# A change to a kernel

A Trainium2 kernel in Tile. Each change is traced through the code before it is run; then its result is given, and at the end why.

## The inputs

From the reference program:

~~~python
D_MODEL = 1024
BATCH = 1
SEQ = 512
DEPTH = 1
DEC_BATCH = 1
DEC_SEQ = 1024
PAST_LEN = 128
GRID_W = 64
NA_HEADS = 8
NA_HEAD_DIM = D_MODEL // 16
NA_WIDTH = NA_HEADS * NA_HEAD_DIM
NA_KH_MAX = 8
NA_KW = 16
GLA_HEADS = 4
GLA_KEY_WIDTH = D_MODEL // 4
GLA_VAL_WIDTH = D_MODEL // 2
GLA_DK = GLA_KEY_WIDTH // GLA_HEADS
GLA_DV = GLA_VAL_WIDTH // GLA_HEADS
GLA_GATE_RANK = 16
GLA_GATE_NORMALIZER = 16.0
GLA_CHUNK = 16
D_FF = 4 * D_MODEL
RMS_EPS = 1e-6
IN_WIDTHS = (NA_WIDTH, NA_WIDTH, NA_WIDTH, GLA_KEY_WIDTH, GLA_KEY_WIDTH, GLA_VAL_WIDTH, GLA_VAL_WIDTH, GLA_GATE_RANK, GLA_GATE_RANK, D_MODEL, D_MODEL)
D_IN = sum(IN_WIDTHS)
kernel_name = 'hybrid_na_gla_encoder'
_first_inputs = setup_inputs
_narrow_inputs = setup_inputs
~~~

The reference program's inputs, by name, type and shape:

~~~text
x_prompt: float32 [1, 512, 1024]
x_sample: float32 [1, 1024, 1024]
norm_mix_g: float32 [1, 1024]
w_in: float32 [1, 1024, 5152]
b_in: float32 [1, 5152]
na_rpb: float32 [1, 8, 15, 31]
gk_fwd_w: float32 [1, 16, 256]
gk_fwd_b: float32 [1, 256]
gk_bwd_w: float32 [1, 16, 256]
gk_bwd_b: float32 [1, 256]
gla_norm_g: float32 [1, 128]
w_br_na: float32 [1, 512, 1024]
w_br_gla: float32 [1, 512, 1024]
w_out: float32 [1, 1024, 1024]
norm_mlp_g: float32 [1, 1024]
w_up: float32 [1, 1024, 4096]
w_down: float32 [1, 4096, 1024]
norm_final_g: float32 [1024]
~~~

## The kernel

This version passes the check below. Parts that the changes do not touch are left out, as marked.

~~~python
from contextlib import ExitStack
import numpy as np
import concourse.bass as bass
import concourse.tile as tile
from concourse import mybir
from concourse._compat import with_exitstack
F32 = mybir.dt.float32
F32R = mybir.dt.float32r
U8 = mybir.dt.uint8
AF = mybir.ActivationFunctionType
ALU = mybir.AluOpType
PSUM = bass.MemoryType.PSUM
DRAM = bass.MemoryType.DRAM
NT = 1536
# ... lines 15 to 21 left out
class Ring:
    def __init__(self, nc, raw, rawtag, nraw, pool, tag, nslots, items):
        self.nc, self.raw, self.pool, self.items = nc, raw, pool, items
        self.rawtag, self.tag, self.nraw, self.nslots = rawtag, tag, nraw, nslots
        self.loaded, self.parts = [], []
    def load(self):
        i = len(self.loaded)
        t = self.raw.tile([128, 1024], F32, tag=self.rawtag, bufs=self.nraw, name=f"{self.tag}r{i}")
        self.nc.sync.dma_start(t, self.items[i])
        self.loaded.append(t)
    def split(self):
        i = len(self.parts)
        t = self.loaded[i]
        hi = self.pool.tile([128, 1024], F32R, tag=self.tag + "h", bufs=self.nslots, name=f"{self.tag}h{i}")
        lo = self.pool.tile([128, 1024], F32R, tag=self.tag + "l", bufs=self.nslots, name=f"{self.tag}l{i}")
        self.nc.scalar.activation(hi, t, AF.Copy)
        self.nc.vector.tensor_tensor(lo, t, hi.bitcast(F32), op=ALU.subtract)
        self.parts.append((hi, lo))
    def fill(self, live):
        n = len(self.items)
        while True:
            if len(self.loaded) < n and len(self.loaded) - len(self.parts) < self.nraw:
                self.load()
            elif len(self.parts) < len(self.loaded) and len(self.parts) - live < self.nslots:
                self.split()
            else:
                return
    def step(self, live):
        if len(self.parts) < min(len(self.items), live + self.nslots):
            if len(self.loaded) == len(self.parts):
                self.load()
            self.split()
            if len(self.loaded) < len(self.items):
                self.load()
    def get(self, i):
        return self.parts[i]
@with_exitstack
def tile_trunk(ctx: ExitStack, tc: tile.TileContext, d: dict, y: bass.AP):
    nc = tc.nc
    V, A, G, T, SP = nc.vector, nc.scalar, nc.gpsimd, nc.tensor, nc.sync
    dr = ctx.enter_context(tc.tile_pool(name="dr", bufs=1, space=DRAM))
# ... lines 63 to 73 left out
    h_d = dr.tile([NT, 1024], F32, name="h_d")
    t_d = dr.tile([32, 128, 1024], F32, name="t_d")
    def right(name, bufs=1):
        es = ExitStack()
        return es, es.enter_context(tc.tile_pool(name=name, bufs=bufs, side="right"))
    cst = ctx.enter_context(tc.tile_pool(name="cst", bufs=1))
    rnge = ExitStack()
    raw = rnge.enter_context(tc.tile_pool(name="raw", bufs=1))
    rngp = rnge.enter_context(tc.tile_pool(name="rng", bufs=1))
    banks = {}
    def psum_pool(name, **bufs):
        es = ExitStack()
        banks["pool"] = es.enter_context(tc.tile_pool(name=name, bufs=1, space=PSUM))
        banks["bufs"] = bufs
        return es
    uid = [0]
    def ps(tag):
        uid[0] += 1
        return banks["pool"].tile([128, 512], F32, tag=tag, bufs=banks["bufs"][tag], name=f"ps{tag}{uid[0]}")
    ST = {"q0": 0, "q1": 1, "k0": 2, "k1": 3}
    items, where = [], {}
    def add(name, *aps):
        where[name] = len(items)
        items.extend(aps)
    def add_mv(b):
        add(f"mv{b}", d["wmv"][2 * b], d["wmv"][2 * b + 1])
    for n in ("q0", "k0", "q1"):
        add(n, d["wst"][ST[n]])
    add_mv(4)
    add("k1", d["wst"][3])
    add_mv(1)
    add_mv(5)
    add_mv(2)
    add_mv(3)
    for i in range(8):
        add(f"na{i}", d["wst"][4 + i])
    for i in range(16):
        add(f"gate{i}", d["wst"][12 + i])
# ... lines 112 to 121 stand in the diff
        V.tensor_tensor(lo, src, hi.bitcast(F32), op=ALU.subtract)
    ident = cst.tile([128, 128], F32, name="ident")
    nhalf = cst.tile([128, 4], F32, name="nhalf")
    V.memset(nhalf, -0.5)
    one = cst.tile([128, 1], F32, name="one")
    V.memset(one, 1.0)
    epst = cst.tile([128, 1], F32, name="epst")
    V.memset(epst, EPS)
    def rstd_of(ss, n):
        w = ss.shape[1]
        A.activation(ss, ss, AF.Identity, scale=1.0 / n, bias=epst)
        G.tensor_tensor(ss, ss, nhalf[:, :w], op=ALU.pow)
    def norm_a(src, pool, tag, bufs):
        uid[0] += 1
        xn = pool.tile([128, 1024], F32, tag=tag, bufs=bufs, name=f"xn{uid[0]}")
        ss = pool.tile([128, 1], F32, tag="ss", bufs=4, name=f"ss{uid[0]}")
        A.activation(xn, src, AF.Square, accum_out=ss)
        rstd_of(ss, 1024)
        return xn, ss
    def norm_b(src, gb, xs):
        xn, ss = xs
        V.scalar_tensor_tensor(out=xn, in0=src, scalar=ss, in1=gb, op0=ALU.mult, op1=ALU.mult)
        return xn
    def transp_tile(xn, hi, lo, tag):
        for half in range(2):
            pt = ps(tag)
            for k in range(4):
                T.transpose(pt[:, k * 128:(k + 1) * 128], xn[:, (half * 4 + k) * 128:(half * 4 + k + 1) * 128], ident)
            p3 = pt.rearrange("p (k t) -> p k t", k=4)
            h = hi[:, half * 4:half * 4 + 4]
            A.activation(h, p3, AF.Copy)
            V.tensor_tensor(lo[:, half * 4:half * 4 + 4], p3, h.bitcast(F32), op=ALU.subtract)
# ... lines 154 to 163 left out
    def dense_cm(wname, seg, evac):
        s, si = SEGS[seg]
        wi = where[wname]
        def mm():
            if seg == 0:
                ring.fill(wi)
            hi, lo = ring.get(wi)
            p = ps("d")
            xh, xl = u_hi[s], u_lo[s]
            sl = slice(si * 512, si * 512 + 512)
            for k in range(8):
                wh, wl = hi[:, k * 128:(k + 1) * 128], lo[:, k * 128:(k + 1) * 128]
                T.matmul(p, wh, xh[:, k, sl], start=(k == 0), stop=False)
                T.matmul(p, wh, xl[:, k, sl], start=False, stop=False)
# ... lines 178 to 190 left out
    def tm_half(p, b, i, half):
        hi, lo = ring.get(where[f"mv{b}"] + half)
        for kk in range(4):
            k = half * 4 + kk
            xh, xl = tok_ap(u_hi, k, i), tok_ap(u_lo, k, i)
            wh, wl = hi[:, kk * 256:(kk + 1) * 256], lo[:, kk * 256:(kk + 1) * 256]
# ... lines 197 to 200 left out
    def dense_tm(b, i, evac):
        wi = where[f"mv{b}"]
# ... lines 203 to 221 left out
    def out_cm(dst, cb, row, scale=False):
# ... lines 223 to 231 left out
    def out_na(dst, cb, pair, isq):
        def evac(p, seg):
# ... lines 234 to 243 left out
            hi = stg2.tile([128, n, 8, w], F32R, tag="svr", bufs=1, name=f"nh{uid[0]}")
            lo = stg2.tile([128, n, 8, w], F32R, tag="svl", bufs=1, name=f"nl{uid[0]}")
# ... lines 246 to 279 left out
    def run_dense(units, side=None, period=5.2):
# ... lines 281 to 307 left out
        hi = p0.tile([128, 1152], F32R, tag="v0h", bufs=2, name=f"v0h{half}")
        lo = p0.tile([128, 1152], F32R, tag="v0l", bufs=2, name=f"v0l{half}")
# ... lines 310 to 357 left out
        xn = {}
# ... lines 359 to 411 left out
    for _ in ns:
# ... lines 413 to 457 left out
    for _ in gsd:
# ... lines 459 to 466 left out
        def load(i):
            pair, s, si = segs[i]
            n = SEQ_LEN[s] // 128
            w = f"{pair}{s}{si}"
            t0 = SEQ_OFF[s] + si * 512
            r = slice(pair * 128, pair * 128 + 128)
            q = gl.tile([128, 512], F32, tag="q", bufs=2, name=f"q{w}")
            k = gl.tile([128, 512], F32, tag="k", bufs=2, name=f"k{w}")
            Y = gl.tile([128, 1024], F32, tag="Y", bufs=2, name=f"Y{w}")
            SP.dma_start(q, glaq_d[r, t0:t0 + 512])
            SP.dma_start(k, glak_d[r, t0:t0 + 512])
            SP.dma_start(Y[:, :512], la_d[2 + pair][:, t0:t0 + 512])
            SP.dma_start(Y[:, 512:], la_d[pair][:, t0:t0 + 512])
            return q, k, Y
# ... lines 481 to 495 left out
        A.activation(two, ident, AF.Copy, scale=0.0, bias=2.0)
# ... lines 497 to 691 left out
    for n_, dst, cb in (("k1", glak_d, 3),):
# ... lines 693 to 704 left out
    for _ in gs:
        pass
    flush()
    for _ in gs:
# ... lines 709 to 714 left out
    ks, qh, ql, vs = {}, {}, {}, {}
    pt = {}
    for hf in range(2):
# ... lines 718 to 728 left out
        for dct, nm in ((ks, "ks"), (qh, "qh"), (ql, "ql")):
            dct[s] = na.tile([128, n], F32, tag=f"{nm}{s}", name=f"{nm}{s}{h}")
        SP.dma_start(ks[s], nk_d[s][h].rearrange("t d n -> (t d) n"))
        for part, dct in enumerate((qh, ql)):
# ... lines 733 to 755 left out
    def subs(s, it):
# ... lines 757 to 767 left out
        for j in PITEM[it]:
# ... lines 769 to 772 left out
            out.append(dict(q=j * 128, k=(g0, ng, 0, 64), win=tl[:, o:o + ng * 64].rearrange("p (g w) -> p g w", g=ng),
                            bias=btile[s, j].rearrange("p (g w) -> p g w", g=ng),
# ... lines 775 to 778 left out
    def st_a(s, h, it):
        x = Item()
        x.s, x.h, x.it, x.u = s, h, it, f"{s}{h}{it}"
        x.ks, x.qf = ks[s].bitcast(F32R).rearrange("p (g y) -> p g y", g=8), [qh[s].bitcast(F32R), ql[s].bitcast(F32R)]
        x.subs = subs(s, it)
        for b in x.subs:
            p = ps("a")
            g0, ng, o, w = b["k"]
            kk = x.ks[:, g0:g0 + ng, o:o + w]
# ... lines 788 to 802 left out
    def st_c(x):
# ... lines 804 to 809 left out
        hi = na.tile([128, 1024], F32R, tag="pth", bufs=2, name=f"pth{x.u}")
        lo = na.tile([128, 1024], F32R, tag="ptl", bufs=2, name=f"ptl{x.u}")
        for b0 in range(0, len(seq), 4):
            part = seq[b0:b0 + 4]
# ... lines 814 to 816 left out
            wd = len(part) * 128
            sl = slice(b0 * 128, b0 * 128 + wd)
            A.activation(hi[:, sl], p[:, :wd], AF.Copy)
            V.tensor_tensor(lo[:, sl], p[:, :wd], hi[:, sl].bitcast(F32), op=ALU.subtract)
        x.hi, x.lo, x.seq = hi, lo, seq
# ... lines 822 to 832 left out
        for i, (sl, g, o, wd) in enumerate(mv):
# ... lines 834 to 836 left out
    def st_e(x, p, oT):
# ... lines 838 to 840 left out
        if x.s == "S":
            o4 = oT.rearrange("p (r j c) -> p j r c", r=16, j=4, c=16)[:, x.it]
            V.tensor_tensor(o4, p[0:64, :256].rearrange("p (r c) -> p r c", r=16), t.rearrange("p (r c) -> p r c", r=16), op=ALU.add)
        else:
            o4 = oT[:, :512].rearrange("p (r j c) -> p j r c", r=8, j=4, c=16)[:, 0::3] if x.it == 0 else oT[:, :512].rearrange("p (r j c) -> p j r c", r=8, j=4, c=16)[:, 1:3]
            V.tensor_tensor(o4, p[0:64, :256].rearrange("p (j r c) -> p j r c", j=2, r=8), t.rearrange("p (j r c) -> p j r c", j=2, r=8), op=ALU.add)
    def na_all():
# ... lines 848 to 858 left out
        for i in range(len(work) + 3):
            if q3 is not None:
# ... lines 861 to 866 left out
            if q2 is not None:
# ... lines 868 to 874 left out
            if q1 is not None:
# ... lines 876 to 878 left out
            if cur is not None:
# ... lines 880 to 887 left out
                    na_load_v("P", h)
            yield 1
    nag = na_all()
    run_dense(gates[NG:45], nag, 3.47)
    for _ in nag:
        pass
    for _ in nag:
# ... lines 895 to 907 stand in the diff
        def load(e):
# ... lines 909 to 938 stand in the diff
        pass
    flush()
    for _ in pr:
        pass
    xre.close()
# ... lines 944 to 962 stand in the diff
        for b in range(2):
            t = p2.tile([128, GT], F32, tag=("ra", "rb")[b], bufs=3, name=f"sg{g}{i}{b}")
            SP.dma_start(t, gate_d[b * 1024 + i * 128:b * 1024 + (i + 1) * 128, g * GT:(g + 1) * GT])
            sgs[i].append(t)
# ... lines 967 to 974 stand in the diff
        a11, a21, a12, a22 = re[:, :384], re[:, 384:], ro[:, :384], ro[:, 384:]
        s1, s2, s3, s4 = s12[:, :384], s12[:, 384:], s34[:, :384], s34[:, 384:]
        V.tensor_tensor(s1, a21, a22, op=ALU.add)
        V.tensor_tensor(s2, s1, a11, op=ALU.subtract)
        V.tensor_tensor(s3, a11, a21, op=ALU.subtract)
# ... lines 980 to 1006 stand in the diff
        (i, _, _), kh = steps[s]
        j = kh * 8 + jj
# ... lines 1009 to 1066 stand in the diff
                    cs = slice(c * 512, c * 512 + 512) if last else slice(0, 1024)
                    V.scalar_tensor_tensor(out=x[:, cs], in0=h[:, cs], scalar=ss, in1=gf[0][:, cs], op0=ALU.mult, op1=ALU.mult)
# ... lines 1069 to 1076 stand in the diff
            if u < 6 or u in range(8, 20, 2):
                r, x = (0, u) if u < 6 else (1, u // 2 - 4)
                row = x // 3 * GT + r * 384 + x % 3 * 128
                ht = D2[0].tile([128, 1024], F32, name=f"hb{r}{x}")
# ... lines 1081 to 1087 stand in the diff
            s2, t2 = divmod(u + 2, 6)
            if 1 <= t2 < 5:
                for jj in (2 * t2 - 2, 2 * t2 - 1):
                    b_load(s2 + 1, jj)
            ah, al = Ahl.pop(u)
            p = acc[t]
            for jj in range(8):
                bh, bl = Bhl[s, jj]
                T.matmul(p, ah[:, jj], bh, start=(new and jj == 0), stop=False, skip_group_check=True)
                T.matmul(p, ah[:, jj], bl, start=False, stop=False, skip_group_check=True)
                T.matmul(p, al[:, jj], bh, start=False, stop=(kh == 1 and jj == 7), skip_group_check=True)
            a_prep(u + 2)
            if 1 <= t < 5:
                b_prep(s + 1, 2 * t - 2)
                b_prep(s + 1, 2 * t - 1)
            while fo:
                fo.pop()()
            if kh == 1:
                h = hb[rh][t][:, chh * 512:chh * 512 + 512]
                V.tensor_tensor(h, p, h, op=ALU.add)
# ... lines 1108 to 1117 stand in the diff
            while so:
                SP.dma_start(*so.pop(0))
        while fo:
# ... lines 1121 to 1275 stand in the diff
    d = {}
    c = np.ascontiguousarray
    d["x"] = np.concatenate([np.asarray(x_prompt)[0], np.asarray(x_sample)[0]], 0)
    w, b = np.asarray(w_in)[0], np.asarray(b_in)[0]
    naq, nak, nav, gq, gk, gv, gg, lr, gates = 0, 512, 1024, 1536, 1792, 2048, 2560, 3072, 3104
    ar = np.arange(128)
    cols = [gq + ar, gq + 128 + ar, gk + ar, gk + 128 + ar]
    for i in range(4):
# ... lines 1284 to 1286 left out
    def stat(m):
        return m.reshape(-1, 128, m.shape[1]).transpose(1, 0, 2).reshape(128, -1)
    d["wst"] = c(np.stack([stat(w[:, i]) for i in cols]))
    d["bcol"] = c(np.stack([b[i] for i in cols], 1))
    mv = [gv, gv + 256, nav, nav + 256, gg, gg + 256]
    d["wmv"] = c(np.stack([stat(w[h * 512:(h + 1) * 512, m:m + 256]) for m in mv for h in range(2)]))
    v0 = np.concatenate([w[:, gv:gv + 256], w[:, lr:lr + 32]], 1)
    d["wv0"] = c(np.stack([stat(v0[h * 512:(h + 1) * 512]) for h in range(2)]))
    d["lrb"] = c(np.broadcast_to(b[lr:lr + 32], (128, 32)))
    d["brow"] = c(np.stack([np.broadcast_to(b[m:m + 256], (128, 256)) for m in mv]))
# ... lines 1297 to 1303 stand in the diff
    gkm = np.zeros((32, 512), f)
    gkm[:16, :256] = np.asarray(gk_fwd_w)[0]
    gkm[16:, 256:] = np.asarray(gk_bwd_w)[0]
    d["gkw"] = c(np.tile(gkm, (4, 1)))
    gkb = np.concatenate([np.asarray(gk_fwd_b)[0], np.asarray(gk_bwd_b)[0]])
    d["gkb"] = c(gkb.reshape(4, 128).T)
    for n, a in (("gmix", np.asarray(norm_mix_g)[0]), ("gmlp", np.asarray(norm_mlp_g)[0]), ("gfin", np.asarray(norm_final_g))):
        d[n] = c(np.broadcast_to(a, (128, 1024)))
    d["gng"] = c(np.broadcast_to(np.asarray(gla_norm_g)[0], (128, 128)))
    d["ident"] = np.eye(128, dtype=f)
    m = np.zeros((128, 5, 128), f)
    jj, ii = np.meshgrid(ar, ar, indexing="ij")
    for l in range(5):
        m[:, l] = ((jj >> (l + 1)) == (ii >> (l + 1))) & ((jj >> l) != (ii >> l))
# ... lines 1318 to 1320 left out
def _na_bias(rpb):
    tabs = []
    def tab(rows, qr0, j, kr0, nkr):
# ... lines 1324 to 1334 left out
        return np.where(ok[None], rpb[:, dr, dc], np.float32(NEG))
    for j in range(4):
        tabs.append(tab(16, 0, j, 0, 11))
        tabs.append(tab(16, 8, j, 4, 12))
    for j in range(4):
        tabs.append(tab(8, 0, j, 0, 8))
    return np.ascontiguousarray(np.concatenate(tabs, 2).astype(np.float32))
def kernel(**inputs):
# ... lines 1343 to 1347 left out
    for name, a in data.items():
        a = np.ascontiguousarray(a)
        arrays[f"in_{name}_dram"] = a
        aps[name] = nc.dram_tensor(f"in_{name}_dram", a.shape, mybir.dt.from_np(a.dtype), kind="ExternalInput").ap()
# ... lines 1352 to 1358 left out
~~~

## The check

Each version is built for the chip and then run in the instruction-level simulator with its race detector on. The run must end, and the outputs must be finite and agree with the reference within bounds. A version can fail by a data race, a semaphore race, a deadlock, NaN or inf, wrong values, a read of memory that it has not written, or a refusal by the build. The simulator fills memory that was never written with NaN and refuses most reads of bytes that still belong to an earlier tile. Tile gives a tile its slot at its first write; tiles of one tag take their slots in the order in which the code first writes them, while other ready work may be reordered; a deadlock over slots is found when the kernel is built.

## Change 1, to the kernel above

~~~diff
--- before.py
+++ after.py
@@ -112,10 +112,7 @@
     for g in range(2):
         for i in range(8):
             add(f"br{g}.{i}", d["wbr"][i])
-        for i in range(3):
-            add(f"out{g}.{i}", d["wout"][2 * i], d["wout"][2 * i + 1])
-        for i in range(32):
-            add(f"up{g}.{i}", d["wup"][i])
+        add(f"out{g}", *[d["wout"][i] for i in range(8)])
     ring = Ring(nc, raw, "wraw", 2, rngp, "w", 3, items)
     def split_act(hi, lo, src):
         A.activation(hi, src, AF.Copy)
@@ -895,13 +892,16 @@
         pass
     nae.close()
     GT = 768
-    axe, ax = right("ax")
-    x_, h_ = {}, {}
-    def big(pool, tag, nm):
-        return [pool.tile([128, 8, GT], F32R, tag=tag, bufs=2, name=f"{nm}{c}") for c in "hl"]
-    def prep_side(g, pool, tag, xrp, xtag, nb, ahead):
+    Re, R = right("R")
+    x_, m_, h_, st_, c_ = {}, {}, {}, {}, {}
+    def b24(shape, dt, nm):
+        return R.tile([128] + shape, dt, tag="b24", bufs=2, name=nm)
+    def q12(shape, nm):
+        return p2.tile([128] + shape, F32R, tag="q12", bufs=8, name=nm)
+    def halves(nm):
+        return [[q12([4, GT], f"{nm}{c}{e}") for e in range(2)] for c in "hl"]
+    def prep_side(g, xrp, xtag, nb, wd):
         base = g * GT
-        x_[g] = big(pool, tag, f"x{g}")
         xh, xl = x_[g]
         todo = [("g", i) for i in range(6)] + [("n", i) for i in range(8)]
         ld = {}
@@ -909,30 +909,32 @@
             if e >= len(todo):
                 return
             kind, i = todo[e]
-            t = xrp.tile([128, 512 if g == 0 else 1024], F32, tag=xtag, bufs=nb, name=f"xr{g}{e}")[:, :512]
+            t = xrp.tile([128, wd], F32, tag=xtag, bufs=nb, name=f"xr{g}{e}")[:, :512]
             if kind == "n":
                 SP.dma_start(t[:, :384], nao_d[i // 2 * 128:(i // 2 + 1) * 128, base + i % 2 * 384:base + i % 2 * 384 + 384])
             else:
                 SP.dma_start(t, go_d[base + i * 128:base + (i + 1) * 128])
             ld[e] = t
-        for e in range(ahead):
+        for e in range(nb):
             load(e)
         yield 1
         for e, (kind, i) in enumerate(todo):
             t = ld.pop(e)
             if kind == "n":
                 sl = slice(i % 2 * 384, i % 2 * 384 + 384)
-                split_act(xh[:, i // 2, sl], xl[:, i // 2, sl], t[:, :384])
+                split_act(xh[0][:, i // 2, sl], xl[0][:, i // 2, sl], t[:, :384])
             else:
                 p = ps("b")
                 for k in range(4):
                     T.transpose(p[:, k * 128:(k + 1) * 128], t[:, k * 128:(k + 1) * 128], ident)
                 sl = slice(i * 128, (i + 1) * 128)
-                split_act(xh[:, 4:8, sl], xl[:, 4:8, sl], p.rearrange("p (k t) -> p k t", k=4))
-            load(e + ahead)
+                split_act(xh[1][:, :, sl], xl[1][:, :, sl], p.rearrange("p (k t) -> p k t", k=4))
+            load(e + nb)
             yield 1
+    x0 = [b24([8, GT], F32R, f"x0{c}") for c in "hl"]
+    x_[0] = [[t[:, 0:4], t[:, 4:8]] for t in x0]
     xre, xr = right("xr")
-    pr = prep_side(0, ax, "actA", xr, "xr", 6, 6)
+    pr = prep_side(0, xr, "xr", 4, 512)
     next(pr)
     run_dense(gates[45:], pr, 1.0)
     for _ in pr:
@@ -944,19 +946,8 @@
     ph1.close()
     p2e = ExitStack()
     p2 = p2e.enter_context(tc.tile_pool(name="p2", bufs=1))
-    wde, wd = right("wd")
-    dn = Ring(nc, wd, "draw", 1, wd, "dn", 2, [a for _ in range(2) for a in [d["wout"][6], d["wout"][7]]])
-    dn.load()
-    def load_h(g):
-        h_[g] = []
-        for t in range(6):
-            x = p2.tile([128, 1024], F32, tag=f"h{t}", name=f"h{g}{t}")
-            SP.dma_start(x, d["x"][g * GT + t * 128:g * GT + (t + 1) * 128])
-            h_[g].append(x)
-    def load_g(pool, nm, g):
-        t = pool.tile([128, 1024], F32, tag="gn", name=f"{nm}{g}")
-        SP.dma_start(t, d[nm])
-        return t
+    def tmp(nm):
+        return R.tile([128, 1024], F32, tag="tmp", bufs=2, name=nm)
     sgs = {}
     def sg_load(g, i):
         sgs[i] = []
@@ -967,8 +958,157 @@
     def sg_act(i):
         for t in sgs[i]:
             A.activation(t, t, AF.Sigmoid)
+    def br(g, hook):
+        m_[g] = halves(f"m{g}")
+        mh, ml = m_[g]
+        xh, xl = x_[g]
+        late = []
+        for i in range(8):
+            wi = where[f"br{g}.{i}"]
+            ring.fill(wi)
+            if i + 2 < 8:
+                sg_load(g, i + 2)
+            if i + 1 < 8:
+                sg_act(i + 1)
+            sg = sgs.pop(i)
+            wh, wl = ring.get(wi)
+            for hf in range(2):
+                sl = slice(hf * 384, hf * 384 + 384)
+                for b in (1, 0):
+                    p = ps(("da", "cb")[hf][b])
+                    for k in range(4):
+                        e = b * 4 + k
+                        es = slice(e * 128, e * 128 + 128)
+                        T.matmul(p[:, :384], wh[:, es], xh[b][:, k, sl], start=(k == 0), stop=False)
+                        T.matmul(p[:, :384], wh[:, es], xl[b][:, k, sl], start=False, stop=False)
+                        T.matmul(p[:, :384], wl[:, es], xh[b][:, k, sl], start=False, stop=(k == 3))
+                    if hf and not b and i == 6:
+                        ring.fill(wi + 1)
+                    V.tensor_tensor(sg[b][:, sl], p[:, :384], sg[b][:, sl], op=ALU.mult)
+                V.tensor_tensor(sg[0][:, sl], sg[0][:, sl], sg[1][:, sl], op=ALU.add)
+                mo = mh[i // 4][:, i % 4, sl]
+                A.activation(mo, sg[0][:, sl], AF.Copy)
+                if late:
+                    late.pop()()
+                late.append(lambda o=ml[i // 4][:, i % 4, sl], a=sg[0][:, sl], b=mo: V.tensor_tensor(o, a, b.bitcast(F32), op=ALU.subtract))
+                if i == 7:
+                    late.pop()()
+            hook(i)
+    ssa, ssb = {}, {}
+    def load_h(g):
+        h_[g] = b24([6, 1024], F32, f"h{g}")
+        for t in range(6):
+            SP.dma_start(h_[g][:, t], d["x"][g * GT + t * 128:g * GT + (t + 1) * 128])
+    def square(g, t, half):
+        s = p2.tile([128, 1], F32, name=f"ss{g}{t}{half}")
+        A.activation(ps("d"), h_[g][:, t, half * 512:half * 512 + 512], AF.Square, accum_out=s)
+        if half == 0:
+            A.activation(s, s, AF.Identity, scale=1.0 / 1024, bias=epst)
+            ssa[g, t] = s
+        else:
+            A.activation(s, s, AF.Identity, scale=1.0 / 1024, bias=ssa[g, t])
+            G.tensor_tensor(s, s, nhalf[:, :1], op=ALU.pow)
+            ssb[g, t] = s
+    def norm_h(g, t):
+        h = h_[g][:, t]
+        V.scalar_tensor_tensor(out=h, in0=h, scalar=ssb[g, t], in1=gm, op0=ALU.mult, op1=ALU.mult)
+    def trans_h(g, t):
+        for half in range(2):
+            pt = ps("d")
+            for k in range(4):
+                T.transpose(pt[:, k * 128:(k + 1) * 128], h_[g][:, t, (half * 4 + k) * 128:(half * 4 + k + 1) * 128], ident)
+            A.activation(st_[g][:, t // 3 * 2 + half, :, t % 3 * 128:t % 3 * 128 + 128], pt.rearrange("p (k t) -> p k t", k=4), AF.Copy)
+    def h_out(g, t):
+        SP.dma_start(h_d[g * GT + t * 128:g * GT + (t + 1) * 128], h_[g][:, t])
+    def wout(g, hook):
+        mh, ml = m_[g]
+        for n in range(2):
+            for kq in range(4):
+                wi = where[f"out{g}"] + n * 4 + kq
+                ring.fill(wi)
+                if kq == 0:
+                    acc = [ps("aabbcc"[t]) for t in range(6)]
+                wh, wl = ring.get(wi)
+                for t in range(6):
+                    sl = slice(t * 128, t * 128 + 128)
+                    for kk in range(2):
+                        k = kq * 2 + kk
+                        es = slice(kk * 512, kk * 512 + 512)
+                        a, b = mh[k // 4][:, k % 4, sl], ml[k // 4][:, k % 4, sl]
+                        T.matmul(acc[t], a, wh[:, es], start=(k == 0), stop=False, skip_group_check=True)
+                        T.matmul(acc[t], a, wl[:, es], start=False, stop=False, skip_group_check=True)
+                        T.matmul(acc[t], b, wh[:, es], start=False, stop=(k == 7), skip_group_check=True)
+                    if kq == 3:
+                        hs = h_[g][:, t, n * 512:n * 512 + 512]
+                        V.tensor_tensor(hs, acc[t], hs, op=ALU.add)
+                hook(n * 4 + kq)
     LEFT = ("11", "12", "22", "s1", "s2", "s3", "s4")
     Ad = {(i, kh, g): dr.tile([3, 128, 8, 128], F32, name=f"ad{i}{kh}{g}") for i in LEFT for kh in range(2) for g in range(2)}
+    def t_load(j, x=None):
+        if x is None:
+            x = [tmp(f"tq{j}{e}") for e in range(2)]
+        for e in range(2):
+            SP.dma_start(x[e], d["wdn"][2 * j + e])
+        return x
+    def t_sums(j, x):
+        b11, b12, b21, b22 = x[0][:, :512], x[0][:, 512:], x[1][:, :512], x[1][:, 512:]
+        V.tensor_tensor(b11, b12, b11, op=ALU.subtract)
+        V.tensor_tensor(b12, b22, b12, op=ALU.subtract)
+        V.tensor_tensor(b22, b22, b11, op=ALU.subtract)
+        V.tensor_tensor(b21, b21, b22, op=ALU.subtract)
+        for e in range(2):
+            SP.dma_start(t_d[2 * j + e], x[e])
+    tq = {}
+    BANK = (0, 1, 0, 2, 0, 1, 0)
+    def part(g, i, src, e):
+        if e == 0:
+            c_[g, i] = q12([2, 4, 384], f"c{g}{i}")
+        c, ks = c_[g, i], slice(2 * e, 2 * e + 2)
+        A.activation(c[:, 0, ks], src, AF.Copy)
+        V.tensor_tensor(c[:, 1, ks], src, c[:, 0, ks].bitcast(F32), op=ALU.subtract)
+    def factors(g, s1, s4):
+        q = [[st_[g][:, x, 2 * e:2 * e + 2] for e in range(2)] for x in range(4)]
+        sub = lambda o, a, b: V.tensor_tensor(o, a, b, op=ALU.subtract)
+        out = {}
+        for e in range(2):
+            out["p1", e] = lambda e=e: part(g, 0, q[0][e], e)
+            out["s1", e] = lambda e=e: V.tensor_tensor(s1[e], q[2][e], q[3][e], op=ALU.add)
+            out["p5", e] = lambda e=e: part(g, 1, s1[e], e)
+            out["s3", e] = lambda e=e: sub(q[2][e], q[0][e], q[2][e])
+            out["s2", e] = lambda e=e: sub(q[0][e], s1[e], q[0][e])
+            out["p6", e] = lambda e=e: part(g, 2, q[0][e], e)
+            out["p2", e] = lambda e=e: part(g, 3, q[1][e], e)
+            out["s4", e] = lambda e=e: sub(s4[e] if s4 else q[1][e], q[1][e], q[0][e])
+            out["p7", e] = lambda e=e: part(g, 4, q[2][e], e)
+            out["p3", e] = lambda e=e: part(g, 5, s4[e] if s4 else q[1][e], e)
+            out["p4", e] = lambda e=e: part(g, 6, q[3][e], e)
+        return out
+    uraw, uhl, utile = {}, {}, [None]
+    def u_load(p, es=(0, 1)):
+        if p < 32:
+            for e in es:
+                x = raw.tile([128, 1024], F32, tag="wraw", bufs=2, name=f"ux{p}{e}") if p % 2 == 0 else tmp(f"ux{p}{e}")
+                SP.dma_start(x, d["wup"][p % 16 * 2 + e])
+                uraw.setdefault(p, []).append(x)
+    def u_prep(n):
+        if n >= 224:
+            return
+        p, i = divmod(n, 7)
+        x = uraw[p]
+        b11, b21, b12, b22 = x[0][:, :512], x[0][:, 512:], x[1][:, :512], x[1][:, 512:]
+        src = (b11, b11, b11, b21, b12, b22, b21)[i]
+        op = {1: (b11, b12, b11), 2: (b11, b22, b11), 4: (b12, b22, b12), 6: (b21, b21, b11)}.get(i)
+        if op:
+            V.tensor_tensor(*op, op=ALU.subtract)
+        if n % 2 == 0:
+            utile[0] = [rngp.tile([128, 1024], F32R, tag=f"w{c}", bufs=3, name=f"uw{c}{n}") for c in "hl"]
+        sl = slice(n % 2 * 512, n % 2 * 512 + 512)
+        hi, lo = utile[0][0][:, sl], utile[0][1][:, sl]
+        split_act(hi, lo, src)
+        uhl[n] = hi, lo
+        if i == 6:
+            uraw.pop(p)
+            u_load(p + 2)
     def left_factors(g, j, re, ro):
         s12 = p2.tile([128, GT], F32, tag="ra", bufs=3, name=f"s12{g}{j}")
         s34 = p2.tile([128, GT], F32, tag="rb", bufs=3, name=f"s34{g}{j}")
@@ -980,27 +1120,85 @@
         V.tensor_tensor(s4, a12, s2, op=ALU.subtract)
         for i, x in zip(LEFT, (a11, a12, a22, s1, s2, s3, s4)):
             SP.dma_start(Ad[i, j // 8, g][:, :, j % 8].rearrange("t p c -> p t c"), x.rearrange("p (t c) -> p t c", t=3))
+    def up_all(side):
+        tail = [None]
+        for n in range(224):
+            p, i = divmod(n, 7)
+            g, j = divmod(p, 16)
+            if i == 0:
+                bank = {}
+                sc = p2.tile([128, GT], F32, tag="ra", bufs=3, name=f"sc{p}")
+                sd = p2.tile([128, GT], F32, tag="rb", bufs=3, name=f"sd{p}")
+            b = BANK[i]
+            new = b not in bank
+            if new:
+                bank[b] = ps("abc"[b])[:, :384]
+            wh, wl = uhl.pop(n)
+            c = c_[g, i]
+            for k in range(4):
+                es = slice(k * 128, k * 128 + 128)
+                T.matmul(bank[b], wh[:, es], c[:, 0, k], start=(new and k == 0), stop=False, skip_group_check=True)
+                T.matmul(bank[b], wh[:, es], c[:, 1, k], start=False, stop=False, skip_group_check=True)
+                T.matmul(bank[b], wl[:, es], c[:, 0, k], start=False, stop=(k == 3), skip_group_check=True)
+            if i == 0 and tail[0]:
+                tail[0]()
+            elif i == 1:
+                A.activation(sc[:, :384], bank[0], AF.Copy)
+            elif i == 2:
+                A.activation(sc[:, 384:], bank[1], AF.Copy)
+            elif i == 3:
+                A.activation(sd[:, :384], bank[0], AF.Copy)
+            elif i == 4:
+                re = p2.tile([128, GT], F32, tag="ra", bufs=3, name=f"re{p}")
+                ro = p2.tile([128, GT], F32, tag="rb", bufs=3, name=f"ro{p}")
+                V.tensor_tensor(re[:, :384], bank[2], sc[:, :384], op=ALU.add)
+                A.activation(re[:, :384], re[:, :384], AF.Relu)
+                A.activation(re[:, :384], re[:, :384], AF.Square)
+            elif i == 5:
+                V.tensor_tensor(ro[:, 384:], bank[0], sc[:, 384:], op=ALU.add)
+            elif i == 6:
+                V.tensor_tensor(ro[:, :384], bank[1], sd[:, :384], op=ALU.add)
+                A.activation(ro, ro, AF.Relu)
+                A.activation(ro, ro, AF.Square)
+                def end(g=g, j=j, re=re, ro=ro, x=bank[0]):
+                    A.activation(re[:, 384:], x, AF.Relu)
+                    A.activation(re[:, 384:], re[:, 384:], AF.Square)
+                    left_factors(g, j, re, ro)
+                tail[0] = end
+            u_prep(n + 4)
+            for f in side.get(n, ()):
+                f()
+        tail[0]()
     PROD = [("11", 0, (0, 0)), ("s2", 0, (0, 1)), ("s3", 0, (1, 1)), ("22", 0, (1, 0)), ("s1", 1, (1, 1)), ("s4", 1, (0, 1)), ("12", 2, (0, 0))]
     RIGHT = {"11": "11", "s2": "t2", "s3": "t3", "22": "t4", "s1": "t1", "s4": "22", "12": "21"}
     steps = [(x, kh) for x in PROD for kh in range(2)]
     units = [(s, t) for s in range(14) for t in range(6)]
-    D1, D2 = [None], [None]
-    Araw, Ahl, Bhl = {}, {}, {}
+    D2, D3, dt = [None], [None], {}
+    Araw, Ahl, Bhl, Braw = {}, {}, {}, {}
+    def dt_tile(e):
+        dt[e] = b24([6144], F32R, f"dt{e}")
     def a_load(u):
         if u < len(units):
             s, t = units[u]
             (i, _, _), kh = steps[s]
-            x = D1[0].tile([128, 8, 128], F32R, tag="al", bufs=4, name=f"al{u}")
-            SP.dma_start(x.bitcast(F32), Ad[i, kh, t // 3][t % 3])
+            if u < 2:
+                x = dt["raw"][:, u * 1024:u * 1024 + 1024].rearrange("p (k c) -> p k c", k=8)
+            else:
+                x = D2[0].tile([128, 8, 128], F32R, tag="al", bufs=4, name=f"al{u}").bitcast(F32)
+            SP.dma_start(x, Ad[i, kh, t // 3][t % 3])
             Araw[u] = x
     def a_prep(u):
         if u < len(units):
-            lo = Araw.pop(u)
-            hi = D1[0].tile([128, 8, 128], F32R, tag="ah", bufs=4, name=f"ah{u}")
-            A.activation(hi, lo.bitcast(F32), AF.Copy)
-            V.tensor_tensor(lo, lo.bitcast(F32), hi.bitcast(F32), op=ALU.subtract)
+            x = Araw.pop(u)
+            if u < 2:
+                hi, lo = [dt[1][:, o:o + 1024].rearrange("p (k c) -> p k c", k=8) for o in (2048 + u * 2048, 3072 + u * 2048)]
+            else:
+                hi, lo = D2[0].tile([128, 8, 128], F32R, tag="ah", bufs=4, name=f"ah{u}"), x.bitcast(F32R)
+            split_act(hi, lo, x)
             Ahl[u] = hi, lo
-    Braw = {}
+    def b0(jj, c):
+        o = jj % 6 * 1024 + c * 512
+        return dt[jj // 6][:, o:o + 512]
     def b_load(s, jj):
         if s >= 14:
             return
@@ -1009,58 +1207,40 @@
         w = RIGHT[i]
         src = d["wdn"] if w[0] != "t" else t_d
         e, c = {"11": (0, 0), "21": (1, 0), "22": (1, 1), "t1": (0, 0), "t3": (0, 1), "t4": (1, 0), "t2": (1, 1)}[w]
-        pool = D1[0] if s == 0 else D2[0]
-        x = pool.tile([128, 512], F32, tag="bq", bufs=2 if s == 0 else 12, name=f"bq{s}{jj}")
+        if s == 0:
+            x = dt["raw"][:, (jj, jj - 2)[jj > 5] * 512:][:, :512]
+        else:
+            x = D2[0].tile([128, 512], F32, tag="bq", bufs=12, name=f"bq{s}{jj}")
         SP.dma_start(x, src[2 * j + e][:, c * 512:c * 512 + 512])
         Braw[s, jj] = x
     def b_prep(s, jj):
         if s >= 14:
             return
-        pool = (D1, D2)[s % 2][0]
-        hi = pool.tile([128, 512], F32R, tag="bh", bufs=8, name=f"bh{s}{jj}")
-        lo = pool.tile([128, 512], F32R, tag="bl", bufs=8, name=f"bl{s}{jj}")
-        split_act(hi, lo, Braw.pop((s, jj)))
+        x = Braw.pop((s, jj))
+        if s == 0:
+            hi, lo = b0(jj, 0), b0(jj, 1)
+        else:
+            pool = (D3, D2)[s % 2][0]
+            hi = pool.tile([128, 512], F32R, tag="bh", bufs=8, name=f"bh{s}{jj}")
+            lo = pool.tile([128, 512], F32R, tag="bl", bufs=8, name=f"bl{s}{jj}")
+        split_act(hi, lo, x)
         Bhl[s, jj] = hi, lo
-    def t_load(j, pool, tags):
-        x = [pool.tile([128, 1024], F32, tag=tags[e], bufs=2 if tags[0] == "dnh" else 4, name=f"tq{j}{e}") for e in range(2)]
-        for e in range(2):
-            SP.dma_start(x[e], d["wdn"][2 * j + e])
-        return x
-    def t_sums(j, x):
-        b11, b12, b21, b22 = x[0][:, :512], x[0][:, 512:], x[1][:, :512], x[1][:, 512:]
-        V.tensor_tensor(b11, b12, b11, op=ALU.subtract)
-        V.tensor_tensor(b12, b22, b12, op=ALU.subtract)
-        V.tensor_tensor(b22, b22, b11, op=ALU.subtract)
-        V.tensor_tensor(b21, b21, b22, op=ALU.subtract)
-        for e in range(2):
-            SP.dma_start(t_d[2 * j + e], x[e])
-    def d_start(part):
-        if part == 0:
-            for u in range(4):
-                a_load(u)
-        if part < 4:
-            b_load(0, 2 * part)
-            b_load(0, 2 * part + 1)
-        if part > 0:
-            b_prep(0, 2 * part - 2)
-            b_prep(0, 2 * part - 1)
-        if part in (2, 3):
-            a_prep(part - 2)
     def d_all():
-        hb, acc, ssa = ([], []), {}, {}
+        hb, acc, sa = ([], []), {}, {}
         gf = []
+        D3e = None
         def fin(t, rh, last=False):
             h = hb[rh][t]
             row = t // 3 * GT + rh * 384 + t % 3 * 128
-            x = D2[0].tile([128, 1024], F32, tag="x", bufs=3, name=f"xf{t}{rh}")
+            x = D3[0].tile([128, 1024], F32, tag="x", bufs=3, name=f"xf{t}{rh}")
             if rh:
-                ss = D2[0].tile([128, 1], F32, tag="ss", bufs=4, name=f"sf{t}")
+                ss = D3[0].tile([128, 1], F32, tag="ss", bufs=4, name=f"sf{t}")
                 A.activation(x, h, AF.Square, accum_out=ss)
                 rstd_of(ss, 1024)
             else:
-                ss = D2[0].tile([128, 1], F32, tag="ss", bufs=4, name=f"sg{t}")
+                ss = D3[0].tile([128, 1], F32, tag="ss", bufs=4, name=f"sg{t}")
                 A.activation(x[:, :512], h[:, :512], AF.Square, accum_out=ss)
-                A.activation(ss, ss, AF.Identity, scale=1.0 / 1024, bias=ssa[t])
+                A.activation(ss, ss, AF.Identity, scale=1.0 / 1024, bias=sa[t])
                 G.tensor_tensor(ss, ss, nhalf[:, :1], op=ALU.pow)
             def out():
                 for c in range(2 if last else 1):
@@ -1069,8 +1249,13 @@
                     so.append((y[row:row + 128, cs], x[:, cs]))
             return out
         fo, so = [], []
+        a_load(2)
+        a_load(3)
         for u, (s, t) in enumerate(units):
             (i, ch, (rh, chh)), kh = steps[s]
+            if u == 6:
+                Re.close()
+                D3e, D3[0] = right("D3")
             if t == 0 and kh == 0 and (s == 0 or steps[s - 1][0][1] != ch):
                 acc = {x: ps("aabbcc"[x]) for x in range(6)}
             new = kh == 0 and (s == 0 or steps[s - 1][0][1] != ch)
@@ -1081,7 +1266,8 @@
                 SP.dma_start(ht, h_d[row:row + 128])
                 hb[r].append(ht)
             if u == 40:
-                gf.append(load_g(D2[0], "gfin", 9))
+                gf.append(D3[0].tile([128, 1024], F32, name="gfin"))
+                SP.dma_start(gf[0], d["gfin"])
             if u == 0:
                 for jj in range(2):
                     b_load(1, jj)
@@ -1108,10 +1294,10 @@
                 if i == "s1":
                     fo.append(fin(t, 1))
                 elif i == "s4":
-                    ssa[t] = D2[0].tile([128, 1], F32, name=f"sa{t}")
-                    jk = D2[0].tile([128, 1024], F32, tag="x", bufs=3, name=f"jk{t}")
-                    A.activation(jk[:, :512], h, AF.Square, accum_out=ssa[t])
-                    A.activation(ssa[t], ssa[t], AF.Identity, scale=1.0 / 1024, bias=epst)
+                    sa[t] = D2[0].tile([128, 1], F32, name=f"sa{t}")
+                    jk = D3[0].tile([128, 1024], F32, tag="x", bufs=3, name=f"jk{t}")
+                    A.activation(jk[:, :512], h, AF.Square, accum_out=sa[t])
+                    A.activation(sa[t], sa[t], AF.Identity, scale=1.0 / 1024, bias=epst)
                 elif i == "12":
                     fo.append(fin(t, 0, t == 5))
             a_load(u + 4)
@@ -1121,155 +1307,126 @@
             fo.pop()()
         while so:
             SP.dma_start(*so.pop(0))
-    for g in range(2):
-        base = g * GT
-        d0 = g * 2
-        pa, pb = ((ax, "actA"), (p2, "actB")) if g == 0 else ((p2, "actB"), (ax, "actA"))
-        xh, xl = x_[g]
-        mh, ml = big(*pb, f"m{g}")
-        if g == 0:
-            sg_load(0, 0)
-        sg_load(g, 1)
-        sg_act(0)
-        load_h(g)
-        gm = load_g(p2, "gmlp", g)
-        late = []
-        for i in range(8):
-            wi = where[f"br{g}.{i}"]
-            ring.fill(wi)
-            if i + 2 < 8:
-                sg_load(g, i + 2)
-            if i + 1 < 8:
-                sg_act(i + 1)
-            sg = sgs.pop(i)
-            wh, wl = ring.get(wi)
-            for hf in range(2):
-                sl = slice(hf * 384, hf * 384 + 384)
-                for b in (1, 0):
-                    p = ps(("da", "cb")[hf][b])
-                    for k in range(4):
-                        e = b * 4 + k
-                        es = slice(e * 128, e * 128 + 128)
-                        T.matmul(p[:, :384], wh[:, es], xh[:, e, sl], start=(k == 0), stop=False)
-                        T.matmul(p[:, :384], wh[:, es], xl[:, e, sl], start=False, stop=False)
-                        T.matmul(p[:, :384], wl[:, es], xh[:, e, sl], start=False, stop=(k == 3))
-                    if hf and not b and i == 6:
-                        ring.fill(wi + 1)
-                    V.tensor_tensor(sg[b][:, sl], p[:, :384], sg[b][:, sl], op=ALU.mult)
-                V.tensor_tensor(sg[0][:, sl], sg[0][:, sl], sg[1][:, sl], op=ALU.add)
-                A.activation(mh[:, i, sl], sg[0][:, sl], AF.Copy)
-                if late:
-                    late.pop()()
-                late.append(lambda o=ml[:, i, sl], a=sg[0][:, sl], b=mh[:, i, sl]: V.tensor_tensor(o, a, b.bitcast(F32), op=ALU.subtract))
-                if i == 7:
-                    late.pop()()
-        x2h, x2l = big(*pa, f"n{g}")
-        def x2(t, xn):
-            sl = slice(t * 128, t * 128 + 128)
-            transp_tile(xn, x2h[:, :, sl], x2l[:, :, sl], "b")
-        xns = {}
-        def wout_mm(tt, b):
-            if b < 3:
-                r, wi = ring, where[f"out{g}.{b}"]
-            else:
-                r, wi = dn, d0
-            p = [ps("d") for _ in tt]
-            for half in range(2):
-                if half and len(tt) > 1:
-                    ring.fill(wi + 1)
-                wh, wl = r.get(wi + half)
-                for e, t in enumerate(tt):
-                    sl = slice(t * 128, t * 128 + 128)
-                    for kk in range(4):
-                        k = half * 4 + kk
-                        es = slice(kk * 256, kk * 256 + 256)
-                        T.matmul(p[e][:, :256], mh[:, k, sl], wh[:, es], start=(k == 0), stop=False)
-                        T.matmul(p[e][:, :256], mh[:, k, sl], wl[:, es], start=False, stop=False)
-                        T.matmul(p[e][:, :256], ml[:, k, sl], wh[:, es], start=False, stop=(k == 7))
-                    if half:
-                        hs = h_[g][t][:, b * 256:(b + 1) * 256]
-                        V.tensor_tensor(hs, p[e][:, :256], hs, op=ALU.add)
-        for b in range(2):
-            for t in range(4):
-                wout_mm((t,), b)
-                if t == 0:
-                    ring.fill(where[f"out{g}.{b}"])
-                if t == 2:
-                    dn.step(d0)
-            wout_mm((4, 5), b)
-        ring.fill(where[f"out{g}.2"])
-        for t in range(6):
-            wout_mm((t,), 2)
-            if t > 0:
-                norm_b(h_[g][t - 1], gm, xns[t - 1])
-            if t > 1:
-                x2(t - 2, xns.pop(t - 2)[0])
-            wout_mm((t,), 3)
-            xns[t] = norm_a(h_[g][t], p2, "tmp", 3)
-        ring.step(where[f"up{g}.0"])
-        ring.step(where[f"up{g}.0"])
-        hd = {}
-        def up(f, hf):
-            wi = where[f"up{g}.{f}"]
-            wh, wl = ring.get(wi)
-            if hf == 0:
-                hd[f] = p2.tile([128, GT], F32, tag=("ra", "rb")[f % 2], bufs=3, name=f"r{g}{f}")
-            sl = slice(hf * 384, hf * 384 + 384)
-            p = ps("d")
-            for k in range(8):
-                es = slice(k * 128, k * 128 + 128)
-                T.matmul(p[:, :384], wh[:, es], x2h[:, k, sl], start=(k == 0), stop=False)
-                T.matmul(p[:, :384], wh[:, es], x2l[:, k, sl], start=False, stop=False)
-                T.matmul(p[:, :384], wl[:, es], x2h[:, k, sl], start=False, stop=(k == 7))
-            r = hd[f][:, sl]
-            A.activation(r, p[:, :384], AF.Relu)
-            V.tensor_tensor(r, r, r, op=ALU.mult)
-        def h_out(t):
-            SP.dma_start(h_d[base + t * 128:base + (t + 1) * 128], h_[g][t])
-        if g == 1:
-            wde.close()
-            axe.close()
-        for t in range(4):
-            h_out(t)
-        up(0, 0)
-        norm_b(h_[g][5], gm, xns[5])
-        x2(4, xns.pop(4)[0])
-        up(1, 0)
-        x2(5, xns.pop(5)[0])
-        for t in range(4, 6):
-            h_out(t)
-        pr = prep_side(1, p2, "actB", p2, "tmp", 3, 2) if g == 0 else None
-        for f in range(32):
-            if f > 1:
-                up(f, 0)
-            up(f, 1)
-            ring.fill(where[f"up{g}.{f}"] + 1)
-            if f % 2:
-                left_factors(g, f // 2, hd.pop(f - 1), hd.pop(f))
-            if pr is not None and f not in (1, 2):
-                next(pr, 0)
-            if g == 1 and f == 1:
-                D1e, D1[0] = right("D1")
-            if f % 3 == 2 and f < 28:
-                j = g * 8 + f // 3
-                if f > 2:
-                    t_sums(j - 1, tq)
-                if f < 26:
-                    tq = t_load(j, *((wd, ("dnh", "dnl")) if g == 0 else (D1[0], ("al", "ah"))))
-            if g == 1 and f >= 27:
-                d_start(f - 27)
-            if g == 0 and f == 31:
-                sg_load(1, 0)
-        if pr is not None:
-            for _ in pr:
-                pass
+        return D3e
+    x_[1] = halves("x1")
+    gm = R.tile([128, 1024], F32, name="gm")
+    SP.dma_start(gm, d["gmlp"])
+    pr = prep_side(1, R, "tmp", 2, 1024)
+    def hook_b0(i):
+        for _ in range(2):
+            next(pr, 0)
+    def hook_w0(b):
+        if b == 0:
+            load_h(0)
+        if b % 2 == 0:
+            tq[b // 2] = t_load(b // 2)
+        else:
+            t_sums(b // 2, tq.pop(b // 2))
+        if b >= 4:
+            for t in ((0, 1), (2, 3), (4, 5), ())[b - 4]:
+                square(0, t, 0)
+        if b >= 6:
+            sg_load(1, b - 6)
+    def hook_b1(i):
+        if i == 0:
+            for t in range(6):
+                h_out(0, t)
+            st_[0] = b24([4, 4, 384], F32, "st0")
+        if i < 6:
+            square(0, i, 1)
+        if 0 < i < 7:
+            norm_h(0, i - 1)
+        if i > 1:
+            trans_h(0, i - 2)
+        if i % 4 == 1:
+            tq[4 + i // 4] = t_load(4 + i // 4)
+        if i % 4 == 3:
+            t_sums(4 + i // 4, tq.pop(4 + i // 4))
+    fac = {}
+    def run(*names):
+        for g, nm in names:
+            for e in range(2):
+                fac[g][nm, e]()
+    def hook_w1(b):
+        if b == 0:
+            load_h(1)
+            s1 = [p2.tile([128, GT], F32, tag=t, bufs=3, name=f"s1{t}").rearrange("p (k c) -> p k c", k=2) for t in ("ra", "rb")]
+            fac[0] = factors(0, s1, None)
+        if b % 2 == 0 and b < 6:
+            tq[6 + b // 2] = t_load(6 + b // 2)
+        elif b < 6:
+            t_sums(6 + b // 2, tq.pop(6 + b // 2))
+        if b >= 4:
+            for t in ((0, 1), (2, 3), (4, 5), ())[b - 4]:
+                square(1, t, 0)
+        run(*[(0, nm) for nm in (("p1",), ("s1",), ("p5",), ("s3", "s2"), ("p6",), ("p2",), ("s4",), ())[b]])
+        if b in (4, 5):
+            u_load(0, (b - 4,))
+        if b == 6:
+            u_load(1)
+        for n in ((0,), (1, 2), (3,))[b - 5] if b >= 5 else ():
+            u_prep(n)
+    side = {}
+    def at(p, i, f):
+        side.setdefault(7 * p + i, []).append(f)
+    for x, nm in enumerate(("p7", "p3", "p4")):
+        for e in range(2):
+            at(0, 2 * x + e - (x > 1), lambda nm=nm, e=e: fac[0][nm, e]())
+    for t in range(6):
+        at(0, t, lambda t=t: h_out(1, t))
+        at(1 + t // 3, 2 * (t % 3), lambda t=t: square(1, t, 1))
+        at(2 + t, 4, lambda t=t: norm_h(1, t))
+        at(3 + t, 1, lambda t=t: trans_h(1, t))
+    def new_st1():
+        st_[1] = b24([4, 4, 384], F32, "st1")
+    at(2, 0, new_st1)
+    def new_tw():
+        tw = b24([6144], F32, "tw")
+        tq["tw"] = [tw[:, :1024], tw[:, 1024:2048]]
+        s1, s4 = [[tw[:, o + 768 * e:o + 768 * e + 768].rearrange("p (k c) -> p k c", k=2) for e in range(2)] for o in (2048, 3584)]
+        fac[1] = factors(1, s1, s4)
+    at(9, 0, new_tw)
+    for x, nm in enumerate(("p1", "s1", "s3", "s2", "s4")):
+        for e in range(2):
+            at(9 + x, 2 + 3 * e, lambda nm=nm, e=e: fac[1][nm, e]())
+    for x, nm in enumerate(("p5", "p6", "p2", "p7", "p3", "p4")):
+        for e in range(2):
+            at(15, 1 + 2 * x + e, lambda nm=nm, e=e: fac[1][nm, e]())
+    for j, p in zip(range(9, 16), (10, 12, 14, 19, 21, 23, 25)):
+        at(p, 3, lambda j=j: t_load(j, tq["tw"]))
+        at(p + 1, 3, lambda j=j: t_sums(j, tq["tw"]))
+    at(17, 6, lambda: dt_tile(0))
+    at(28, 0, lambda: dt_tile(1))
+    def new_raw():
+        dt["raw"] = p2.tile([128, 3072], F32, tag="q12", bufs=8, name="dtraw")
+    at(20, 0, new_raw)
+    for jj in range(6):
+        at(20 + jj, 5, lambda jj=jj: b_load(0, jj))
+        at(21 + jj + jj // 4, 5, lambda jj=jj: b_prep(0, jj))
+    for jj in (6, 7):
+        at(23 + jj, 0, lambda jj=jj: b_load(0, jj))
+        at(24 + jj, 0, lambda jj=jj: b_prep(0, jj))
+    for u in range(2):
+        at(28, 3 + u, lambda u=u: a_load(u))
+        at(30 + u, 3, lambda u=u: a_prep(u))
+    sg_load(0, 0)
+    sg_load(0, 1)
+    sg_act(0)
+    br(0, hook_b0)
+    for _ in pr:
+        pass
+    wout(0, hook_w0)
+    sg_act(0)
+    br(1, hook_b1)
+    wout(1, hook_w1)
+    up_all(side)
     p2e.close()
     rnge.close()
     D2e = ExitStack()
     D2[0] = D2e.enter_context(tc.tile_pool(name="D2", bufs=1))
-    d_all()
+    D3e = d_all()
     D2e.close()
-    D1e.close()
+    D3e.close()
 def _layout(x_prompt, x_sample, norm_mix_g, w_in, b_in, na_rpb, gk_fwd_w, gk_fwd_b, gk_bwd_w, gk_bwd_b,
             gla_norm_g, w_br_na, w_br_gla, w_out, norm_mlp_g, w_up, w_down, norm_final_g):
     f = np.float32
@@ -1297,7 +1454,7 @@
     br = np.concatenate([np.asarray(w_br_na)[0], np.asarray(w_br_gla)[0]], 0)
     d["wbr"] = c(np.stack([stat(br[:, i * 128:(i + 1) * 128]) for i in range(8)]))
     wo = np.asarray(w_out)[0]
-    d["wout"] = c(np.stack([stat(wo[h * 512:(h + 1) * 512, m * 256:(m + 1) * 256]) for m in range(4) for h in range(2)]))
+    d["wout"] = c(np.stack([stat(wo[k * 256:(k + 1) * 256, n * 512:(n + 1) * 512]) for n in range(2) for k in range(4)]))
     wu = np.asarray(w_up)[0]
     d["wup"] = c(np.stack([stat(wu[:, i * 128:(i + 1) * 128]) for i in range(32)]))
     d["wdn"] = c(np.asarray(w_down)[0].reshape(32, 128, 1024))
~~~

### Trace

1. Hunks in order.
- Items: `out{g}` becomes 8 ring items per layer half; the `up` items go.
- Pools: right pool `R` replaces `ax`. Tag `b24` has 2 slots of 24576 B and `tmp` 2 of 4096 B; `gm` is 4096 B. Pool `p2` gets `q12`, 8 slots of 12288 B.
- `prep_side` writes half tiles; `xr` has 4 slots.
- The `dn` ring and `load_h` tiles go; `br`, `square`, `norm_h`, `trans_h`, `wout` arrive.
- `part`, `factors`, `u_prep`, `up_all` compute the up product in seven products, with banks a, b, c.
- `d_all` takes its first operands from `dt` tiles; `D3` replaces `D1` from u == 6.
- The main loop becomes hooks plus a `side` schedule; `_layout` reshapes `wout`.

2. `wout` layout. `stat(wo[k*256:(k+1)*256, n*512:(n+1)*512])` gives [128, 2*512], and `es = slice(kk * 512, ...)` picks contraction chunk `k = kq * 2 + kk`. For kq = 3, kk = 1 this is chunk 7, where `stop` falls. Item `n * 4 + kq` matches the stack order. A 512-column fp32 output fills one 2 KiB bank, the limit the Trainium skill's PSUM page sets.

3. Is the seven-product algebra right? Views: q0 = A11, q1 = A12, q2 = A21, q3 = A22 from index `t // 3 * 2 + half`. `u_prep`: i=1 makes b11 = B12-B11 (T1); i=2 b11 = B22-T1 (T2); i=4 b12 = B22-B12 (T3); i=6 b21 = B21-T2. Factors per i are A11, S1, S2, A12, S3, S4, A22.
   Banks: bank0 = P1, copied to sc low after i=1's matmuls and before i=2's; then P1+P6, copied to sd at i=3; then +P7 at i=4; then +P4 at i=6. Bank1 = P5, copied to sc high at i=2; then +P3 at i=5. Bank2 = P2.
   Results: re low = P2+P1 = C11; ro high = U3+P5 = C22; ro low = P5+P3+U2 = C12; re high = bank0 = C21. All four agree, the sign of P4 being absorbed by B21-T2.

4. Accumulation across stops. `start=(new and k == 0)` fires once per bank per pair. The PSUM page says engine reads leave has_written bits alone and last_mm clears nothing, so i=2 adds onto P1. The copies at i=1, 2, 3 and the add at i=5 are traced before the next matmul on their bank, and Tile orders same-bank engine pairs within a tensor. The tail reads the old bank0 after the new pair has taken another `a` tile; `acc`'s "aabbcc" needs two `a` slots, so one remains for it.

5. Slots of `q12` (8). x1 takes 4 and m0 4. m1's 4 reuse m0, finished by `wout(0)`. In `wout(1)`, c0 to c3 (b = 0, 2, 4, 5) take x1's four, finished in `br(1)`. c4 to c6 come in pair 0, after m1's last matmul; one slot is left for c[1,0] at (9,2). c[1,1] at (15,1) needs c[0,0], last read at n=105; (15,1) is n=106. c[1,2] starts at n=108 and needs c[0,1], read at 106. c[1,6] is written at 116 and 117, used at 118. `dtraw` first writes at (20,5), after all of g=0's c. No tile waits on itself.

6. Slots of `b24` (2). Order of first writes: x0h, x0l, h0, st0, h1, st1, tw, dt0, dt1. h0 waits for `br(0)`; st0's first write is `trans_h(0, 0)`, also after it. h1 needs h0, whose last read is `trans_h(0, 5)` at i=7 of `br(1)`. st1 is written at (3,1); st0's last read is p4 at (0,4). tw is written at (10,2); h1's last read is at (8,1). dt0 at (21,5); st1's last read is n=117. dt1 at (30,0); tw's last use is `t_sums(15)` at (26,3). The chain always points backwards.

7. Ring tail. At b=4 of `wout(1)` the parts reach item 6 and one raw tile holds item 7, so `u_load(0, (0,))` finds the second `wraw` slot. At b=5 item 7 is split, freeing its slot for the other half. `u_prep(0)` after b=5's matmuls takes item 5's `wh`/`wl` slot, n=2 item 6's, n=4 item 7's. n=6 reuses the tile of n=0, 1, whose matmuls are traced already. `tmp` at b=6 follows `t_sums(8)` at b=5.

8. Do in-place factors overwrite something still needed? For g=0: p1, s1, p5, then s3 before s2 (s3 reads q0 before s2 overwrites it), p6, p2 before s4 overwrites q1. p7 at n=0, 1 precedes use at n=4; p3 at 2, 3 precedes n=5; p4 at 3, 4 precedes n=6. For g=1, p1 at 9 comes before s2 at 12, and s4 has its own area 3584 to 5120 of `tw`, clear of s1 (2048 to 3584) and the weights (0 to 2048).

9. Tags `ra`, `rb` (3 slots). First writes run sc, re, s12, sc of the next pair; `sc` is named before the tail but written at i=1, after s12. sc0 is last read at i=5 of its own pair, so sc1 gets its slot. sd is read only in its written low half.

10. Norm. `square` half 0 runs after n=0 is evacuated (b >= 4); half 1 adds the biased first mean and takes the power. h1: `h_out` at (0,t), second squares at (1,0) to (2,4), `norm_h` at (2+t,4), transposes at (3+t,1). Row t's store precedes its in-place norm, and Tile tracks that hazard. ScalarE writing PSUM in fp32 is permitted by the PSUM page; GpSimd's pow touches only SBUF.

11. Down product start. `b_load(0, 6)` reuses raw 2048:2560, whose jj=4 was split at (26,5); `a_load(0)` at (28,3) overwrites jj 0 and 1, split by (22,5). dt1 holds b 6, 7 in 0:2048 and a 0, 1 in 2048:6144. All of `dtraw`'s readers are traced before `p2e.close()`. Units 0 to 5 read dt; `Re.close()` comes at u=6, and step 2's `D3` tiles are first made after it. `t_d` is covered: j 0 to 3, 4 and 5, 6 to 8, 9 to 15.

12. Space, bytes per partition: R 49152+8192+4096 = 61440; q12 98304; ra/rb 18432; 24 statistics at 32 = 768; rng 24576; raw 8192; total 211712. The old set was 211072 plus 128 for `ss`, so growth is 512. Usable is about 212,800 (229376-16384 less small reserves); printed constants are 512+96 = 608, giving 212320, about 500 to spare.
   Correction to that old total: 211072+128 = 211200, growth 512, as stated. Further constants may stand in left-out lines. While phase 1 is still open, R plus `xr` is 61440+8192 against the earlier 61440; phase 1's tiles are left out, so that sum cannot be formed.
   Later, D2 (139456) plus R is 200896, and it fits with the constants.

13. Weighing. No printed line yields a race, an unwritten read or wrong algebra. Remaining risk: the tight space, then rounding of the extra differences against bounds that are not shown. The riskiest new access is c[1,1] overwriting a g=0 factor during pair 15; the n=105 matmuls, traced before `f()` runs at n=106, close it. The forecast is a pass.

Verdict before the run: it passes the check (chance of passing: 80 in 100).

### Result

The version passed the check. It also gave the right result on a Trainium2 chip.

## Why change 1 passed

A near version deadlocked:

~~~text
DeadlockException: Deadlock detected!
Tile jk001_10602 (needed by I-10603, InstActivation from kernel.py::1005) is waiting for a slot of tag 'ra' of pool 'p2' (bufs=3); all of that tag's slots are held by sg100_10453, sg110_10511, sg120_10527.
Tile wr59_10610 (needed by I-10611, InstDMACopy from kernel.py::30) is waiting for a slot of tag 'wraw' of pool 'raw' (bufs=2); all of that tag's slots are held by wr57_10461, wr58_10525.
If the tiles on a line above must be live at the same time, raise bufs= for their tag or give some of them another tag.
  line 1507, in kernel: with tile.TileContext(nc) as tc:
~~~

From that version to this one (the hunks that bear on the fault; 5 others are left out):

~~~diff
--- before.py
+++ after.py
@@ -1002,6 +1002,5 @@
     def square(g, t, half):
         s = p2.tile([128, 1], F32, name=f"ss{g}{t}{half}")
-        junk = p2.tile([128, GT], F32, tag="ra", bufs=3, name=f"jk{g}{t}{half}")
-        A.activation(junk[:, :512], h_[g][:, t, half * 512:half * 512 + 512], AF.Square, accum_out=s)
+        A.activation(ps("d"), h_[g][:, t, half * 512:half * 512 + 512], AF.Square, accum_out=s)
         if half == 0:
             A.activation(s, s, AF.Identity, scale=1.0 / 1024, bias=epst)
~~~

The fragile place is `hook(i)` in `br(1)`. At i = 0 the `ra` tag's three slots hold `sg100`, `sg110` and `sg120`. `sg100` still has a reader: the last `late` lambda, run only in trip 1.

The near version's `square(0, 0, 1)` wrote `junk`, tile `jk001` of tag `ra`, in that hook, so its ScalarE write waited for `sg100`. The message names exactly those holders. The rest of the cycle is likely; the message does not print it. Trip 1's `ring.fill(wi)` splits ring item 57 before `late.pop()()`. Its ScalarE Copy is traced after `jk001`, and its VectorE subtract before the `late` subtract. So `sg100` stays held, `wr57` stays unsplit, and `wr59` waits on `wr57` and `wr58`, as the second line says.

Here `A.activation(ps("d"), ...)` takes no `ra` slot. The code writes and reads the earlier `d` tiles in `br` before the hook, and nothing reads the new one. The PSUM page allows ScalarE fp32 writes there.

The deciding rule comes from the code and message: under `tc.manual_schedule()`, where each engine issues its instructions in the order written, a new tile must not need a slot whose last reader waits on work queued behind the new tile's own write. A last reader that is merely traced later is not enough: in trip 1 the passing version's `sg_load(1, 3)` also needs `sg100`'s slot before the `late` lambda is traced, but it is a DMA write with no ScalarE work queued behind it. A build deadlock puts nothing on a chip; the passing version also ran right there.

The trace in hindsight. The forecast was right, but the trace only partly reached the reason. Step 9 counted `ra` and `rb` in `up_all` and left out `br(1)`, where the near version stuck; step 10 checked that ScalarE may write PSUM, not why the scratch had to leave `ra`.

Step 12 is false: "211072 plus 128 for `ss`". The old pools sum to 210944, and the 128 makes 211072, so growth is 640, not 512; the new total 211712 stands.

The pass settles the open space sum, which rested on left-out constants and phase-1 tiles, and the doubt about rounding. The count of `d` slots is not printed.

To carry over. When a hook inside a loop gains a scratch tile, count that tag's live slots at the hook, including tiles whose last reader is a deferred lambda run in the next trip behind work queued after the scratch write.
